# Column ranges of the split fp32r matmuls: aligned starts for the full-length projections, packed operands and even halves for the FFN down projection

A Trainium2 kernel in raw Bass, reviewed for correctness before it was run.

## The reference

~~~python
import math
import jax, jax.numpy as jnp
from jax import lax
import numpy as np
D_MODEL = 1024
BATCH = 1
SEQ = 512
DEPTH = 1
DEC_BATCH = 8
DEC_SEQ = 8
PAST_LEN = 4096
PAGE_SIZE = 128
N_META = 16
D_LRU = 1024
LRU_BLOCKS = 16
LRU_BW = D_LRU // LRU_BLOCKS
LRU_CONV = 4
LRU_C = 8.0
ML_HEADS = 4
D_ML = 1024
ML_DH = D_ML // ML_HEADS
MLSTM_CHUNK = 64
D_FF = 2816
FFN_CONV = 3
N_IN = D_LRU + 4 * D_ML + 2 * ML_HEADS + 2 * D_MODEL
EPS = 1e-6
kernel_name = "hawk_mlstm_parallel_gated_convffn_step"
def rms_norm(x, g):
    xf = x.astype(jnp.float32)
    out = xf * lax.rsqrt(jnp.mean(xf * xf, axis=-1, keepdims=True) + EPS)
    return (out * g.astype(jnp.float32)).astype(x.dtype)
def causal_dwconv(u, buf, w, b):
    L = u.shape[1]
    W = w.shape[0]
    full = jnp.concatenate([buf.astype(u.dtype), u], axis=1)
    out = b + sum(full[:, j:j + L] * w[j] for j in range(W))
    return out, full[:, L:]
def rg_lru(x, h0, w_r, b_r, w_i, b_i, lam):
    B, L, C = x.shape
    xb = x.reshape(B, L, LRU_BLOCKS, LRU_BW)
    r = jax.nn.sigmoid(jnp.einsum('blnc,ncd->blnd', xb, w_r).reshape(B, L, C) + b_r)
    i = jax.nn.sigmoid(jnp.einsum('blnc,ncd->blnd', xb, w_i).reshape(B, L, C) + b_i)
    log_a = -LRU_C * r.astype(jnp.float32) * jax.nn.softplus(-lam.astype(jnp.float32))
    a = jnp.exp(log_a)
    inp = jnp.sqrt(-jnp.expm1(2.0 * log_a)) * (i * x).astype(jnp.float32)
    def step(h, t):
        a_t, u_t = t
        h = a_t * h + u_t
        return h, h
    h_last, hs = lax.scan(step, h0.astype(jnp.float32),
                          (jnp.swapaxes(a, 0, 1), jnp.swapaxes(inp, 0, 1)))
    return jnp.swapaxes(hs, 0, 1).astype(x.dtype), h_last
def mlstm_chunk(carry, inp):
    C, n, m = carry
    q, k, v, ig, lf = inp
    L = q.shape[2]
    b = jnp.cumsum(lf, axis=-1)
    causal = jnp.tril(jnp.ones((L, L), dtype=bool))
    dmat = jnp.where(causal, b[..., :, None] - b[..., None, :] + ig[..., None, :], -jnp.inf)
    inter = b + m[..., None]
    m_t = jnp.maximum(jnp.max(dmat, axis=-1), inter)
    w = jnp.exp(dmat - m_t[..., None])
    s = jnp.einsum('bhtd,bhsd->bhts', q, k) * w
    e_int = jnp.exp(inter - m_t)
    num = jnp.einsum('bhts,bhsv->bhtv', s, v) + e_int[..., None] * jnp.einsum('bhtd,bhdv->bhtv', q, C)
    den = jnp.sum(s, axis=-1) + e_int * jnp.einsum('bhtd,bhd->bht', q, n)
    h = num / jnp.maximum(jnp.abs(den), jnp.exp(-m_t))[..., None]
    bL = b[..., -1]
    g = bL[..., None] - b + ig
    m_new = jnp.maximum(bL + m, jnp.max(g, axis=-1))
    decay = jnp.exp(bL + m - m_new)
    wk = jnp.exp(g - m_new[..., None])
    C_new = decay[..., None, None] * C + jnp.einsum('bhs,bhsd,bhsv->bhdv', wk, k, v)
    n_new = decay[..., None] * n + jnp.einsum('bhs,bhsd->bhd', wk, k)
    return (C_new, n_new, m_new), h
def mlstm_seq(q, k, v, ig, lf, C, n, m, lead):
    B, H, Ltot, _ = q.shape
    carry = (C, n, m)
    outs = []
    if lead > 0:
        carry, h0 = mlstm_chunk(carry, (q[:, :, :lead], k[:, :, :lead], v[:, :, :lead],
                                        ig[:, :, :lead], lf[:, :, :lead]))
        outs.append(h0)
    T = Ltot - lead
    cs = math.gcd(T, MLSTM_CHUNK)
    nc = T // cs
    def to_chunks(a):
        a = a[:, :, lead:]
        a = a.reshape(a.shape[:2] + (nc, cs) + a.shape[3:])
        return jnp.moveaxis(a, 2, 0)
    carry, hs = lax.scan(mlstm_chunk, carry,
                         (to_chunks(q), to_chunks(k), to_chunks(v), to_chunks(ig), to_chunks(lf)))
    hs = jnp.moveaxis(hs, 0, 2).reshape(B, H, T, v.shape[-1])
    outs.append(hs)
    return jnp.concatenate(outs, axis=2), carry
def conv_ffn(xn, buf, w_up, cw, cb, w_down):
    up = xn @ w_up
    upc, new_buf = causal_dwconv(up, buf, cw, cb)
    val, gate = jnp.split(upc, 2, axis=-1)
    return (jax.nn.gelu(gate) * val) @ w_down, new_buf
def block(x, lead, st, lp):
    lru_conv_buf, lru_h, C, n, m, ffn_buf = st
    sdt = lru_h.dtype
    B, L, _ = x.shape
    xn = rms_norm(x, lp['norm1_g'])
    z = xn @ lp['w_in'] + lp['b_in']
    sizes = [D_LRU, D_ML, D_ML, D_ML, D_ML, ML_HEADS, ML_HEADS, D_MODEL]
    u, q, k, v, o, ipre, fpre, ga, gb = jnp.split(z, np.cumsum(sizes).tolist(), axis=-1)
    uc, new_lru_conv = causal_dwconv(u, lru_conv_buf, lp['lru_conv_w'], lp['lru_conv_b'])
    ha, new_lru_h = rg_lru(uc, lru_h, lp['lru_w_r'], lp['lru_b_r'], lp['lru_w_i'], lp['lru_b_i'], lp['lru_lambda'])
    def heads(a):
        return a.reshape(B, L, ML_HEADS, ML_DH).transpose(0, 2, 1, 3).astype(jnp.float32)
    qh = heads(q) * (ML_DH ** -0.5)
    kh = heads(k)
    vh = heads(v)
    ig = ipre.astype(jnp.float32).transpose(0, 2, 1)
    lf = jax.nn.log_sigmoid(fpre.astype(jnp.float32)).transpose(0, 2, 1)
    hb, (Cn, nn_, mn) = mlstm_seq(qh, kh, vh, ig, lf, C.astype(jnp.float32), n.astype(jnp.float32),
                                  m.astype(jnp.float32), lead)
    hb = hb.transpose(0, 2, 1, 3)
    hb = hb * lax.rsqrt(jnp.mean(hb * hb, axis=-1, keepdims=True) + EPS)
    hb = (hb.reshape(B, L, D_ML) * lp['mlstm_head_g'].astype(jnp.float32)).astype(x.dtype) * jax.nn.sigmoid(o)
    merged = jax.nn.sigmoid(ga) * (ha @ lp['w_branch_a']) + jax.nn.sigmoid(gb) * (hb @ lp['w_branch_b'])
    x = x + merged @ lp['w_out']
    f, new_ffn = conv_ffn(rms_norm(x, lp['norm2_g']), ffn_buf, lp['w_up'], lp['ffn_conv_w'],
                          lp['ffn_conv_b'], lp['w_down'])
    x = x + f
    return x, (new_lru_conv.astype(sdt), new_lru_h.astype(sdt), Cn.astype(sdt), nn_.astype(sdt),
               mn.astype(sdt), new_ffn.astype(sdt))
def setup_inputs(seed: int = 0) -> dict:
    key = jax.random.key(seed)
    ks = jax.random.split(key, 32)
    def nrm(k, shape, s):
        return jax.random.normal(k, shape, jnp.float32) * s
    f_off = D_LRU + 4 * D_ML + ML_HEADS
    b_in = nrm(ks[11], (DEPTH, N_IN), 0.01)
    b_in = b_in.at[:, f_off:f_off + ML_HEADS].add(jnp.linspace(3.0, 6.0, ML_HEADS))
    a0 = jax.random.uniform(ks[18], (DEPTH, D_LRU), jnp.float32, minval=0.9, maxval=0.999)
    s0 = a0 ** (1.0 / LRU_C)
    lru_lambda = jnp.log(s0) - jnp.log1p(-s0)
    return {
        "x_prompt": nrm(ks[0], (BATCH, SEQ, D_MODEL), 1.0),
        "x_sample": nrm(ks[1], (DEC_BATCH, DEC_SEQ, D_MODEL), 1.0),
        "state_lru_conv": nrm(ks[2], (DEPTH, DEC_BATCH, LRU_CONV - 1, D_LRU), 1.0),
        "state_lru_h": nrm(ks[3], (DEPTH, DEC_BATCH, D_LRU), 0.5),
        "state_mlstm_C": nrm(ks[4], (DEPTH, DEC_BATCH, ML_HEADS, ML_DH, ML_DH), 0.05),
        "state_mlstm_n": nrm(ks[5], (DEPTH, DEC_BATCH, ML_HEADS, ML_DH), 0.05),
        "state_mlstm_m": nrm(ks[6], (DEPTH, DEC_BATCH, ML_HEADS), 1.0),
        "state_ffn_conv": nrm(ks[7], (DEPTH, DEC_BATCH, FFN_CONV - 1, 2 * D_FF), 1.0),
        "meta_tokens": nrm(ks[8], (N_META, D_MODEL), 1.0),
        "norm1_g": 1.0 + nrm(ks[9], (DEPTH, D_MODEL), 0.02),
        "w_in": nrm(ks[10], (DEPTH, D_MODEL, N_IN), D_MODEL ** -0.5),
        "b_in": b_in,
        "lru_conv_w": nrm(ks[12], (DEPTH, LRU_CONV, D_LRU), LRU_CONV ** -0.5),
        "lru_conv_b": nrm(ks[13], (DEPTH, D_LRU), 0.01),
        "lru_w_r": nrm(ks[14], (DEPTH, LRU_BLOCKS, LRU_BW, LRU_BW), LRU_BW ** -0.5),
        "lru_b_r": nrm(ks[15], (DEPTH, D_LRU), 0.01),
        "lru_w_i": nrm(ks[16], (DEPTH, LRU_BLOCKS, LRU_BW, LRU_BW), LRU_BW ** -0.5),
        "lru_b_i": nrm(ks[17], (DEPTH, D_LRU), 0.01),
        "lru_lambda": lru_lambda,
        "mlstm_head_g": 1.0 + nrm(ks[19], (DEPTH, D_ML), 0.02),
        "w_branch_a": nrm(ks[20], (DEPTH, D_LRU, D_MODEL), D_LRU ** -0.5),
        "w_branch_b": nrm(ks[21], (DEPTH, D_ML, D_MODEL), D_ML ** -0.5),
        "w_out": nrm(ks[22], (DEPTH, D_MODEL, D_MODEL), D_MODEL ** -0.5),
        "norm2_g": 1.0 + nrm(ks[23], (DEPTH, D_MODEL), 0.02),
        "w_up": nrm(ks[24], (DEPTH, D_MODEL, 2 * D_FF), D_MODEL ** -0.5),
        "ffn_conv_w": nrm(ks[25], (DEPTH, FFN_CONV, 2 * D_FF), FFN_CONV ** -0.5),
        "ffn_conv_b": nrm(ks[26], (DEPTH, 2 * D_FF), 0.01),
        "w_down": nrm(ks[27], (DEPTH, D_FF, D_MODEL), D_FF ** -0.5),
        "final_g": 1.0 + nrm(ks[28], (D_MODEL,), 0.02),
    }
def reference(x_prompt, x_sample, state_lru_conv, state_lru_h, state_mlstm_C, state_mlstm_n,
              state_mlstm_m, state_ffn_conv, meta_tokens, norm1_g, w_in, b_in, lru_conv_w, lru_conv_b,
              lru_w_r, lru_b_r, lru_w_i, lru_b_i, lru_lambda, mlstm_head_g, w_branch_a, w_branch_b,
              w_out, norm2_g, w_up, ffn_conv_w, ffn_conv_b, w_down, final_g):
    dt = x_prompt.dtype
    bp = x_prompt.shape[0]
    meta = jnp.broadcast_to(meta_tokens[None].astype(dt), (bp, N_META, D_MODEL))
    xp = jnp.concatenate([meta, x_prompt], axis=1)
    xs = x_sample
    new_p = []
    new_s = []
    for l in range(DEPTH):
        lp = {
            'norm1_g': norm1_g[l], 'w_in': w_in[l], 'b_in': b_in[l],
            'lru_conv_w': lru_conv_w[l], 'lru_conv_b': lru_conv_b[l],
            'lru_w_r': lru_w_r[l], 'lru_b_r': lru_b_r[l], 'lru_w_i': lru_w_i[l], 'lru_b_i': lru_b_i[l],
            'lru_lambda': lru_lambda[l], 'mlstm_head_g': mlstm_head_g[l],
            'w_branch_a': w_branch_a[l], 'w_branch_b': w_branch_b[l], 'w_out': w_out[l],
            'norm2_g': norm2_g[l], 'w_up': w_up[l], 'ffn_conv_w': ffn_conv_w[l],
            'ffn_conv_b': ffn_conv_b[l], 'w_down': w_down[l],
        }
        zero = (jnp.zeros((bp, LRU_CONV - 1, D_LRU), dt), jnp.zeros((bp, D_LRU), dt),
                jnp.zeros((bp, ML_HEADS, ML_DH, ML_DH), dt), jnp.zeros((bp, ML_HEADS, ML_DH), dt),
                jnp.zeros((bp, ML_HEADS), dt), jnp.zeros((bp, FFN_CONV - 1, 2 * D_FF), dt))
        xp, sp = block(xp, N_META, zero, lp)
        xs, ss = block(xs, 0, (state_lru_conv[l], state_lru_h[l], state_mlstm_C[l], state_mlstm_n[l],
                               state_mlstm_m[l], state_ffn_conv[l]), lp)
        new_p.append(sp)
        new_s.append(ss)
    def stk(lst, i):
        return jnp.stack([t[i] for t in lst], axis=0)
    y_prompt = rms_norm(xp[:, N_META:], final_g)
    y_sample = rms_norm(xs, final_g)
    return (y_prompt, y_sample,
            stk(new_p, 0), stk(new_p, 1), stk(new_p, 2), stk(new_p, 3), stk(new_p, 4), stk(new_p, 5),
            stk(new_s, 0), stk(new_s, 1), stk(new_s, 2), stk(new_s, 3), stk(new_s, 4), stk(new_s, 5))
_drawn_inputs = setup_inputs
def setup_inputs(seed=0):
    import zlib
    import numpy as np
    out = dict(_drawn_inputs(seed))
    spreads = {}
    factors = {'state_mlstm_n': 3.005,
     'lru_b_r': 23.396,
     'lru_b_i': 8.0,
     'mlstm_head_g': 8.0,
     'norm2_g': 2.866,
     'ffn_conv_b': 7.805,
     'final_g': 7.474}
    for name, (base, spread) in spreads.items():
        noise = np.random.default_rng([zlib.crc32(name.encode()), seed]).standard_normal(out[name].shape)
        drawn = base * np.exp(spread * noise) if base else spread * noise
        out[name] = __import__('jax').numpy.asarray(drawn.astype(out[name].dtype))
    for name, factor in factors.items():
        out[name] = (out[name] * factor).astype(out[name].dtype)
    return out
~~~

## The kernel before

This version passed the check below.

Parts that the change does not touch are left out, as marked.

~~~python
import numpy as np
import concourse.bass as bass
from concourse import mybir
from contextlib import ExitStack
F32 = mybir.dt.float32
F32R = mybir.dt.float32r
ALU = mybir.AluOpType
ACT = mybir.ActivationFunctionType
AX = mybir.AxisListType
ds = bass.ds
D = 1024
P = 128
KT = D // P
SEQ, META = 512, 16
TP = SEQ + META
NB, LS = 8, 8
T = TP + NB * LS
M0 = META - 2
HALF = M0 + 2 * P
BEGIN = 512 - HALF
TD = T - META
TT = -(-T // P)
LAST = T - (TT - 1) * P
TAIL = LAST - NB * LS
NS = NB + 1
HEADS, DH = 4, 256
LW, FW = 4, 3
FF = 2816
UPT = 2 * FF // P
HK = FF // P // 2
BW = 64
EPS = 1e-6
LRU_C = 8.0
LSE_TERMS = 8
LSE_MID = 3
NEG = -1.0e30
D_MAX = 1.0e22
COL_I = D + 4 * D
COL_F = COL_I + HEADS
COL_GA = COL_F + HEADS
COL_GB = COL_GA + D
C_N1, C_N2, C_BIN, C_BGA, C_BGB, C_CW, C_CB, C_BR, C_BI = 0, 8, 16, 56, 64, 72, 104, 112, 120
C_LAM, C_HG, C_H0 = 128, 136, 144
C_NS, C_FCB, C_FG = 256, 320, 364
C_FCW = (384, 384 + UPT, 512)
C_LC = (640, 768)
C_FC = 896
NROW = 15
COL_GROUPS = ((0, 8), (8, NROW))
ROWS = [128, 80, 116, 88, 44, 96, 96] + [88] * 8
B_GATE, B_U, B_GA, B_HEAD0, B_WA = 0, 1, 9, 17, 25
B_HEAD = B_WA
B_GB = B_HEAD + 8 * HEADS
B_WB = B_GB + 8
B_OUT = B_WB + 8
B_FFN = B_OUT + 8
B_HALF = 2 * HK + 8
B_END = B_FFN + 2 * B_HALF
T_COLS = 0
T_XN = 1
XN = 16
T_COLS2 = T_XN + XN
T_GATE = T_COLS2 + 2
T_U = T_GATE + 1
T_GA = T_U + 8
T_HEAD0 = T_GA + 8
SPLIT = 2 * P
GATE_W = 32 + HEADS
# ... lines 69 to 71 left out
PARTS = (1, 2, 0, 3)
TILES, T_NEXT = {}, T_HEAD0
for h_ in range(-1, HEADS):
# ... lines 75 to 84 left out
    if h_ < 0:
        T_WA = T_NEXT
        T_NEXT += 8
LRU_TURN = (3, 6, 9, 11, 13, 15, 17, 19)
LRU_EXP = (4, 7, 10, 12, 14, 16, 18, 20)
LRU_ROOT = (5, 8, 12, 14, 16, 18, 21, 21)
LRU_SPLIT = (6, 9, 13, 15, 17, 19, 22, 23)
LRU_SWAP = (0, 6, 7, 9, 12, 14, 16, 18)
U0 = LW - 1
US = U0 + TP
UGR = LW - 1 + LS
UW = US + UGR * NB
UN = UW - (LW - 1)
UH = UN // 2
# ... lines 99 to 104 left out
TW = TT * P
PAIR = 2 * LS
VW = DH + 1
ORDER = (0, 2, 4, 6, 1, 3, 5, 7)
NKW, NZ = TT + 2, TT + NB
C_SLOTS = NB
def z_of_keys(kappa):
    h, j = divmod(kappa, NKW)
    return NZ * h + (j + 1 if j < TT else TT + 4 * (j - TT + 1))
T_WB = T_NEXT
T_OUT = T_WB + 8
T_FFN = T_OUT + 8
T_FIN = T_FFN + 2 * B_HALF
FC_SET = P // 18
FC = -(-UPT // FC_SET)
TB = 4 * T
SLOT = 4 * HK * P
WS = P + 16
GROW = 640
LINE = 256
SHIFT = 192
UP0 = FW - 1
US0 = UP0 + SEQ
UG = FW - 1 + LS
UW_F = US0 + UG * NS
CV_N = SEQ + UG * NB
FFN_SLOTS = 4
def ffn_tile(h, idx):
    return T_FFN + B_HALF * h + idx
def ffn_bank(n):
    h, idx = divmod(n, B_HALF)
# ... lines 136 to 144 left out
class Chain:
# ... lines 146 to 156 left out
    def loop(self, first, last, per, body):
# ... lines 158 to 163 left out
        self.base, self.n = 0, start + per * (last - first)
def grouped(ap, g):
    return ap.rearrange("p (b l) -> p b l", l=g)
def windows(ap):
    return bass.AP(ap.tensor, ap.offset, [ap.ap[0], [PAIR, 4], [1, 2 * PAIR]])
def late_pairs(ap):
    return grouped(ap, 2 * PAIR)[:, :, PAIR:2 * PAIR]
N0 = TP + PAIR
def flat(ap):
    return ap.rearrange("p o t -> p (o t)")
def hybrid_layer(nc, a, o):
    w_in, b_in = a["w_in"][0], a["b_in"][0]
    ctx = ExitStack()
    with ctx:
# ... lines 178 to 180 left out
        def sem(name):
            return ctx.enter_context(nc.semaphore(name))
        o_a = 6 * SLOT
        o_c = o_a + 16 * TB + LINE
        o_b = o_c + 8 * TB
        o_h = o_b + 8 * TB
        o_p = o_h + 85568
        stage = sb("stage", [P, 2, HK * P], 0)
        whi = sb("whi", [P, 2, HK * P], 2 * SLOT, F32R)
        wlo = sb("wlo", [P, 2, HK * P], 4 * SLOT, F32R)
        def shifted(name, off):
            return sb(name, [P, 8 * T + 2], off, F32R)[:, 2:].rearrange("p (k t) -> p k t", t=T)
        ulast = stage[:, 0, D:D + 8 * 27].rearrange("p (f n) -> p f n", n=27)
        hlast = stage[:, 0, D + 224:D + 224 + 72].rearrange("p (b f) -> p b f", f=8)
        xh = shifted("xh", o_a + SHIFT)
        xl = shifted("xl", o_a + SHIFT + 8 * TB)
        merged = sb("merged", [P, 8, T], o_c)
        hb = sb("hb", [P, 8, T], o_b)
        gs = sb("gate_scratch", [HEADS, 6, T], o_b)
        sq_tok = [sb(f"sq_tok{j}", [P, D], o_b + 4 * D * j) for j in range(2)]
        resid = sb("resid", [P, 8, T], o_b)
        x_raw = sb("x_raw", [P, 8, T], o_c)
        diag = [sb(f"rms_diag{i}", [P, P], o_b + 8 * D + 512 * i) for i in range(TT)]
        xn_full = [sb(f"xn_full{i}", [P, T - SPLIT], o_b + 8 * D + 512 * TT + 4 * (T - SPLIT) * i) for i in range(6)]
        assert 8 * D + 512 * TT + 24 * (T - SPLIT) <= 8 * TB
        x_tok = sb("x_tok", [P, TT, D], o_h)
        rrow = sb("rms_row", [P, T], o_h + 4 * D * TT)
        SB = 6 * TB + 10272 + 384
# ... lines 209 to 251 left out
        qn = sb("q_n", [P, 2, P], end[0])
        pt = sb("p_t", [P, P], end[1])
        nsq = sb("num_sq", [P, DH], end[1] + 512)
        kw = [sb(f"k_w{s}", [P, DH], end[2 + s]) for s in range(3)]
        n_rows = sb("n_rows", [72, P], end[0] + 1024)
        mask = sb("mask", [P, 2, P], end[5])
        gbs = sb("sig_gb", [P, 8, T], o_h)
        mh = shifted("mh", o_h + SB + LINE - 96)
        ml = shifted("ml", o_h + SB + LINE - 96 + 8 * TB)
        xsq = sb("x_sq", [P, 2, T], o_c)
        rbc = sb("rstd", [P, T], o_c + 2 * TB)
        fout = sb("f_out", [18 * FC_SET, FC, P], o_c + 3 * TB)
        gh = sb("gh", [P, HK, GROW], o_h, F32R)
        gl = sb("gl", [P, HK, GROW], o_h + 4 * HK * GROW, F32R)
        r = o_h + 8 * HK * GROW
        up = sb("up", [P, 2, UW_F], r)
        cv = sb("conv", [P, 2, CV_N + 4], r + 8 * UW_F)
        r += 8 * UW_F + 8 * (CV_N + 4)
        flast = sb("f_last", [P, UPT, 18], r)
        pr = sb("product", [P, TD], o_c + 3 * TB + 8 * D)
        whi3 = sb("whi_third", [P, HK * P], o_p - 2 * SLOT - 64, F32R)
        wlo3 = sb("wlo_third", [P, HK * P], o_p - SLOT - 64, F32R)
        assert r + 72 * UPT <= o_p - 2 * SLOT - 64
        gate_in_w = stage[:, 0, D + 296:D + 296 + 8 * KT].rearrange("p (k c) -> p k c", c=8)
        ghi, glo = whi3[:, 0:KT * GATE_W], wlo3[:, 0:KT * GATE_W]
        def gate_columns(ap):
            return bass.AP(ap.tensor, ap.offset, [ap.ap[0], [GATE_W, KT], [32, 2], [1, HEADS]])
        def spaced(w):
            return w[:, 0:KT * WS].rearrange("p (k m) -> p k m", m=WS)[:, :, 0:P]
        def packed(ap):
            return ap.rearrange("p (k m) -> p k m", m=P)
        def ffn_weight(i):
# ... lines 284 to 312 left out
        adram = nc.dram_tensor("decay_rows", [HEADS, TW], F32, kind="Internal").ap()
        xdram = nc.dram_tensor("x_turned", [P, 8 * T], F32, kind="Internal").ap()
        edram = nc.dram_tensor("inter_rows", [HEADS, T], F32, kind="Internal").ap()
        ring = ctx.enter_context(nc.psum_tensor("ring", [P, 2, 2, 512], F32))
        bank = ctx.enter_context(nc.psum_tensor("bank", [P, 4, 512], F32))
        wide = [ring[:, s].rearrange("p h t -> p (h t)") for s in range(2)]
        def X(n):
            return bank[:, n % 2, 272:272 + P]
        def Y(n):
            return bank[:, n % 2, 0:VW]
        def NU(n):
            return bank[:, n % 2, 400:432]
        ZP = bank[:, 2:4, 0:VW]
        by = bank[:, 2]
        def bank2(s):
            return bank[:, 2 * s:2 * s + 2].rearrange("p h t -> p (h t)")
        def of(z, t0=0, t1=T):
            return z[:, BEGIN + t0:BEGIN + t1]
        def of_first(z, t0=0, t1=T):
            return z[:, SPLIT + t0:SPLIT + t1]
        def ring_bank(n):
            return ring[:, n % 4 // 2, n % 2]
        def halves(m0):
            return (m0, HALF), (HALF, T)
        def turned(name, h):
            if h:
                return wide[TILES[name, h] % 2]
            return bank2(1 if name == "ltok" else 0)
        def ffn_out(n):
            s = ffn_bank(n)
            return wide[(T_FFN + s) % 2] if s < 2 else bank2(s - 2)
# ... lines 344 to 346 left out
        CUT = 2 * P
# ... lines 348 to 397 left out
        act_step, dve_step, pool_step = sem("act_step"), sem("dve_step"), sem("pool_step")
        def aview(ap):
            return ap.rearrange("(r c) -> r c", c=P)
        block = ctx.enter_context(nc.Block())
        @block.sync
        def _(sp):
            def kview(w, kt_):
                return w.rearrange("(k p) m -> p k m", p=P)
            def load(b, slot, src, c0, k0=0, kn=KT):
                sp.dma_start(stage[:, slot, 0:kn * P].rearrange("p (k m) -> p k m", m=P),
                             src.rearrange("(k p) m -> p k m", p=P)[:, k0:k0 + kn, c0]
# ... lines 409 to 418 left out
            def load_tile(dst, sems, i):
                if i == 0:
                    sp.dma_start(dst[0:META, 0], meta).then_inc(sems[0], 16)
                    sp.dma_start(dst[META:P, 0], xp[0:P - META]).then_inc(sems[0], 16)
                elif i < TT - 1:
                    sp.dma_start(dst[:, i], xp[P * i - META:P * i - META + P]).then_inc(sems[i], 16)
                else:
                    sp.dma_start(dst[0:TAIL, i], xp[SEQ - TAIL:SEQ]).then_inc(sems[i], 16)
# ... lines 427 to 576 left out
            sp.wait_ge(x_spill, 16)
            sp.dma_start(flat(resid[:, :, :]), xdram).then_inc(x2_in, 16)
            with sp.Fori(2, 4) as i:
                for j in range(2):
# ... lines 581 to 620 left out
            for i in range(TT):
                sp.wait_ge(y_act, i + 1)
                sp.wait_ge(y_dve, i + 1)
                if i == 0:
                    sp.dma_start(yp[0:P - META], y[META:P, 0]).then_inc(y_out, 16)
                elif i < TT - 1:
                    sp.dma_start(yp[P * i - META:P * i - META + P], y[:, i]).then_inc(y_out, 16)
                else:
                    sp.dma_start(yp[SEQ - TAIL:SEQ], y[0:TAIL, i]).then_inc(y_out, 16)
                    sp.dma_start(ys, y[TAIL:LAST, i]).then_inc(y_out, 16)
            for s, n in ((lru_out, 4), (m_out, 2), (cp_out, 4), (n_out, 2), (f_out, 2 * FC_SET),
                         (y_out, 6)):
                sp.wait_ge(s, 16 * n)
        @block.gpsimd
        def _(pool):
            st = Chain(pool, pool_step)
            st(pool.memset(ident[:, :], 0.0))
            st(pool.memset(misc[:, :], 1.0))
            st.wait()
            st.link(pool.memset(eps, EPS))
            pool.memset(ones[:, :], 1.0).then_inc(const_done, 1)
            st.link(pool.affine_select(out=ident[:, :], in_=ident[:, :], compare_op=ALU.not_equal, fill=1.0, base=0,
                                  pattern=[[-1, P]], channel_multiplier=1))
            st(pool.memset(ghi.bitcast(F32), 0.0))
            st(pool.memset(glo.bitcast(F32), 0.0))
            st.wait()
            pool.memset(misc[:, 200:201], 0.0).then_inc(const_done, 1)
            st.link(pool.memset(mask[:, :, :], 0.0))
            st.link(pool.affine_select(out=mask[:, :, :], in_=mask[:, :, :], compare_op=ALU.is_ge, fill=NEG, base=0,
                                  pattern=[[0, 2], [1, P]], channel_multiplier=-1))
            st.wait()
            for b in range(NB):
                c0 = 2 * PAIR * (b // 2) + PAIR + LS * (b % 2)
                m = mask[:, 1, c0:c0 + LS]
                st.link(pool.affine_select(out=m, in_=m, compare_op=ALU.is_ge, fill=NEG, base=-c0,
                                      pattern=[[0, LS]], channel_multiplier=1))
# ... lines 657 to 662 left out
            def lo(b, slot, n):
                pool.wait_ge(w_hi, b + 1)
                pool.tensor_tensor(spaced(wlo[:, slot]), packed(stage[:, slot, 0:n]), spaced(whi[:, slot]).bitcast(F32),
                                   ALU.subtract).then_inc(w_lo, 1)
            def los(b0, n, size):
                with pool.Fori(0, n // 2) as i:
                    for j in range(2):
                        lo(b0 + 2 * i + j, (b0 + j) % 2, size)
            def xn_low(n):
                f, t0, t1 = job(n)
                pool.wait_ge(xn_hi, n + 1)
                pool.tensor_tensor(xl[:, f, t0:t1], xn_full[n % 6][:, 0:t1 - t0], xh[:, f, t0:t1].bitcast(F32),
                                   ALU.subtract).then_inc(xn_lo, 1)
            xn_low(0)
            xn_low(1)
            pool.wait_ge(w_hi, 1)
            pool.tensor_tensor(gate_columns(glo), gate_in_w.rearrange("p k (g h) -> p k g h", h=HEADS),
                               gate_columns(ghi).bitcast(F32), ALU.subtract).then_inc(w_lo, 1)
            for n in range(2, 8):
                xn_low(n)
# ... lines 683 to 696 left out
            for i in range(2 * B_HALF):
# ... lines 698 to 703 left out
                else:
                    pool.tensor_tensor(l_, stage[:, b % 2, :], w_.bitcast(F32), ALU.subtract).then_inc(w_lo, 1)
        @block.scalar
        def _(act):
            st = Chain(act, act_step)
            def hi(b, slot, n, t, loaded):
                act.wait_ge(w_loaded[slot], loaded)
                if t is not None:
                    act.wait_ge(tile_done, t)
                act.activation(spaced(whi[:, slot]), packed(stage[:, slot, 0:n]), ACT.Copy).then_inc(w_hi, 1)
            def loads_of(b):
                return 16 * ((b + 1) // 2)
# ... lines 716 to 746 left out
            def raw_copy(n):
                f, t0, t1 = job(n)
                act.wait_ge(tile_done, T_XN + n + 1)
                act.activation(x_raw[:, f, t0:t1], ring_bank(n)[:, 0:t1 - t0], ACT.Copy).then_inc(raw_done, 1)
            def row_copy(part):
                t0, t1 = (0, SPLIT) if part == 0 else (SPLIT, T)
                act.wait_ge(rb_psum, part + 1)
                act.activation(rrow[:, t0:t1], bank[:, 3 - part, 0:t1 - t0], ACT.Copy).then_inc(rb_ready, 1)
            def xn_high(n):
                f, t0, t1 = job(n)
                act.wait_ge(tile_evicted, T_XN + n + 1)
                act.activation(xh[:, f, t0:t1], xn_full[n % 6][:, 0:t1 - t0], ACT.Copy).then_inc(xn_hi, 1)
            def columns(t, m0, m1):
                act.wait_ge(tile_done, t + 1)
# ... lines 761 to 769 left out
            act.wait_ge(tile_done, T_COLS + 1)
            act.activation(cols[:, C_N1:C_N1 + 8], ring_bank(3)[:, 0:8], ACT.Copy).then_inc(tile_evicted, 1)
            for n in range(4):
                raw_copy(n)
# ... lines 774 to 924 left out
            for g in range(31):
# ... lines 926 to 942 left out
                elif g == 24:
                    act.wait_ge(lc_done, 1)
                    st(act.activation(conv_out[:, :], bank2(0)[0:27, :], ACT.Copy))
                    act.activation(h_out[:, :], bank2(1)[0:72, 0:P], ACT.Copy).then_inc(lc_ready, 1)
            act.wait_ge(gt_done, 1)
            act.activation(guard, bank[:, 3, 0:4 * TT], ACT.Exp, scale=-1.0).then_inc(guard_ready, 1)
# ... lines 949 to 957 left out
            def hb_split(f):
                act.activation(xh[:, f, M0:], hb[:, f, M0:], ACT.Copy).then_inc(hb_hi, 1)
            def norm_root(h):
                act.wait_ge(var_done, h + 1)
# ... lines 962 to 985 left out
            def wb_pair(i):
                for j in range(2):
# ... lines 988 to 991 left out
                    past()
                    act.activation(flat(mh[:, ds(f, 1), M0:]), flat(merged[:, ds(f, 1), M0:]), ACT.Copy).then_inc(m_hi, 1)
            wb_pair(0)
            act.wait_ge(n_turned, 1)
            act.activation(n_rows[:, :], by[0:72, 0:P], ACT.Copy).then_inc(n_ready, 1)
            wb_pair(1)
            with act.Fori(2, 4) as i:
                wb_pair(i)
            def ffn_hi(i):
# ... lines 1001 to 1004 left out
                if i % B_HALF < 2 * HK:
                    act.activation(spaced(ffn_weight(i)[0]), packed(stage[:, b % 2, 0:D]), ACT.Copy).then_inc(w_hi, 1)
                else:
                    act.activation(ffn_weight(i)[0], stage[:, b % 2, :], ACT.Copy).then_inc(w_hi, 1)
            def out_pair(i, final=False):
                for j in range(2):
# ... lines 1011 to 1019 left out
                    act.activation(flat(xh[:, ds(f, 1), M0:]), flat(resid[:, ds(f, 1), M0:]), ACT.Copy,
                                   scale=cols[:, ds(f + C_N2, 1)]).then_inc(x2_hi, 1)
                    act.activation(xsq[:, j, M0:], flat(resid[:, ds(f, 1), M0:]), ACT.Square).then_inc(xsq_done, 1)
            with act.Fori(0, 3) as i:
                out_pair(i)
            out_pair(3, final=True)
            def rms_root():
                act.wait_ge(ssum_done, 1)
                act.activation(rbc[:, M0:], of(bank2(0), M0), ACT.Sqrt, scale=1.0 / D, bias=eps).then_inc(frms, 1)
            rms_root()
            ffn_hi(2)
            for h in range(2):
                i0 = B_HALF * h
                def gelu(k_):
                    act.wait_ge(gate_conv, HK * h + k_ + 1)
                    act.activation(cv[:, 1, 0:CV_N], cv[:, 1, 0:CV_N], ACT.Gelu_apprx_tanh).then_inc(gelu_done, 1)
                def product_hi(k_):
                    act.wait_ge(prod_done, HK * h + k_ + 1)
                    act.activation(gh[:, k_, META - M0:T - M0], pr[:, :], ACT.Copy).then_inc(g_hi, 1)
                for k_ in range(HK):
                    if h or k_:
                        ffn_hi(i0 + 2 * k_ + 2)
                    if k_:
                        gelu(k_ - 1)
                    ffn_hi(i0 + 2 * k_ + 3)
                    if k_:
                        product_hi(k_ - 1)
                gelu(HK - 1)
                ffn_hi(i0 + 2 * HK + 2)
                product_hi(HK - 1)
                if h == 0:
# ... lines 1051 to 1082 left out
            for n, (t0, t1) in enumerate(((META, CUT), (CUT, T))):
                act.wait_ge(fin_first, n + 1)
                act.activation(fsq[2][:, t0:t1], resid[:, 7, t0:t1], ACT.Square).then_inc(fin_sq, 1)
            def root(n):
                i0, i1 = (0, 2) if n == 0 else (2, TT)
# ... lines 1088 to 1099 left out
        def _(dve):
            st = Chain(dve, dve_step)
            stt, ts, tt, cpy = dve.scalar_tensor_tensor, dve.tensor_scalar, dve.tensor_tensor, dve.tensor_copy
            def mul_add(out, in0, scalar, in1, op0=ALU.mult, op1=ALU.add):
                return stt(out=out, in0=in0, scalar=scalar, in1=in1, op0=op0, op1=op1)
            def square_tile(i, count):
# ... lines 1106 to 1112 left out
            def rms_diag(i, roots):
                n = P if i < TT - 1 else LAST
                dve.wait_ge(rms_done, roots)
                st.link(dve.reciprocal(rms[0:n, i:i + 1], rms[0:n, i:i + 1]))
                ts(diag[i][0:n, 0:n], ident[0:n, 0:n], rms[0:n, i:i + 1], None, ALU.mult).then_inc(diag_done, 1)
            def xn_scaled(n):
                f, t0, t1 = job(n)
# ... lines 1120 to 1148 left out
            dve.wait_ge(w_lo, 1)
            tt(spaced(wlo[:, 1]), packed(stage[:, 1, 0:D]), spaced(whi[:, 1]).bitcast(F32), ALU.subtract).then_inc(w_lo, 1)
            xn_scaled(8)
            xn_scaled(9)
# ... lines 1153 to 1182 left out
            def lru_rates():
                L_ = cols[:, C_LAM:C_LAM + 8]
# ... lines 1185 to 1189 left out
                st.link(tt(lam[4], lam[4], lam[1], ALU.add))
                ts(negc, lam[4], -LRU_C, None, ALU.mult).then_inc(negc_ready, 1)
                st(cpy(nst[:, 1:NS, :], cols[:, C_NS:C_NS + 64].rearrange("p (b n) -> p b n", n=8)))
            def conv(f):
# ... lines 1194 to 1274 left out
            def gates_inter():
                A, M = yy, s4
# ... lines 1277 to 1351 left out
            for h in range(HEADS):
# ... lines 1353 to 1378 left out
                for c in range(TT):
# ... lines 1380 to 1386 left out
                    def keys(j, wcol):
                        kappa = NKW * h + j
                        if kappa >= 3:
                            dve.wait_ge(z_done, z_of_keys(kappa - 3))
                        ts(kw[kappa % 3][:, :], kt[s][:, c], wcol, None, ALU.mult).then_inc(kw_done, 1)
                    def update_prompt():
                        dve.wait_ge(z_done, kap + 1)
# ... lines 1394 to 1437 left out
                    dve.wait_ge(sq_done, n + 1)
                    mul_add(rtok, nss, 1.0 / DH, ng, ALU.mult, ALU.add).then_inc(var_done, 1)
                    for idx in range(4):
                        update_sample(idx)
                    dve.wait_ge(root_done, h + 1)
                    st.link(dve.reciprocal(rtok, rtok))
                    for i in range(TT):
                        ts(nt[:, i, 0:DH], nt[:, i, 0:DH], rtok[:, i:i + 1], None, ALU.mult).then_inc(nt_scaled, 1)
                    for idx in range(4, 8):
                        update_sample(idx)
# ... lines 1448 to 1464 left out
            dve.wait_ge(w_lo, b)
            tt(spaced(wlo[:, b % 2]), packed(stage[:, b % 2, 0:D]), spaced(whi[:, b % 2]).bitcast(F32), ALU.subtract).then_inc(w_lo, 1)
            def wb_pair(i):
                for j in range(2):
# ... lines 1469 to 1471 left out
                    dve.wait_ge(tile_evicted, t)
                    tt(flat(g_), of(wide[(T_WB + j) % 2], M0), flat(g_), ALU.mult).then_inc(tile_evicted, 1)
                    dve.wait_ge(tile_evicted, t + 1)
                    tt(flat(m_), flat(m_), flat(g_), ALU.add).then_inc(m_done, 1)
                    dve.wait_ge(m_hi, f + 1)
                    tt(flat(ml[:, ds(f, 1), M0:]), flat(m_), flat(mh[:, ds(f, 1), M0:]).bitcast(F32), ALU.subtract
# ... lines 1478 to 1485 left out
            def out_pair(i):
                for j in range(2):
                    f, t = 2 * i + j, T_OUT + 2 * i + j
                    r_ = resid[:, ds(f, 1), M0:]
                    dve.wait_ge(tile_done, t + 1)
                    tt(flat(r_), of(wide[(T_OUT + j) % 2], M0), flat(r_), ALU.add).then_inc(tile_evicted, 1)
                    dve.wait_ge(x2_hi, f + 1)
                    mul_add(flat(xl[:, ds(f, 1), M0:]), flat(r_), cols[:, ds(f + C_N2, 1)],
                            flat(xh[:, ds(f, 1), M0:]).bitcast(F32), ALU.mult, ALU.subtract).then_inc(x2_lo, 1)
                    dve.wait_ge(xsq_done, f + 1)
                    st.wait()
                    st(tt(rbc[:, M0:], rbc[:, M0:], xsq[:, j, M0:], ALU.add))
            st(dve.memset(rbc[:, :], 0.0))
            st.loop(0, 4, 2, out_pair)
            st.wait()
            dve.memset(misc[:, 204:205], 0.0).then_inc(sq_sum, 1)
            dve.wait_ge(frms, 1)
            dve.reciprocal(rbc[:, M0:], rbc[:, M0:]).then_inc(rbc_done, 1)
            dve.wait_ge(rbc_done, 1)
            def accumulate(m):
                dve.wait_ge(fin_sq, m + 1)
                if m > 1:
                    dve.wait_ge(fin_acc, m - 1)
                tt(facc[:, META:T], facc[:, META:T], fsq[1 + m % 2][:, META:T], ALU.add).then_inc(fin_acc, 1)
            for g_ in (gh, gl):
                st(dve.memset(g_[:, :, 0:META - M0].bitcast(F32), 0.0))
            hist = cols[:, C_FC:C_FC + P * NB].rearrange("p (b c) -> p b c", c=P)
            for h in range(2):
                def evict_up(k_, j):
                    idx = 2 * k_ + j
                    t, ft = ffn_tile(h, idx), k_ + HK * h + UPT // 2 * j
                    z, U = ffn_out(B_HALF * h + idx), up[:, j]
                    dve.wait_ge(tile_done, t + 1)
                    st(tt(grouped(U[:, US0:UW_F - UG], UG)[:, :, FW - 1:], grouped(of(z, TP), LS),
                          grouped(rbc[:, TP:T], LS), ALU.mult))
                    tt(U[:, 0:US0], of(z, M0, TP), rbc[:, M0:TP], ALU.mult).then_inc(tile_evicted, 1)
                    st(cpy(grouped(U[:, US0:UW_F - UG], UG)[:, :, 0:FW - 1], hist[:, :, ft:ft + UPT + 1:UPT]))
                    dve.wait_ge(tile_evicted, t + 1)
# ... lines 1524 to 1536 left out
                    else:
                        st(ins)
                def product(k_):
                    dve.wait_ge(gelu_done, HK * h + k_ + 1)
                    if k_ or h:
                        dve.wait_ge(g_lo, HK * h + k_)
                    st.wait()
                    st(tt(grouped(pr[:, SEQ:TD], LS), grouped(cv[:, 0, US0:US0 + UG * NB], UG)[:, :, 0:LS],
                          grouped(cv[:, 1, US0:US0 + UG * NB], UG)[:, :, 0:LS], ALU.mult))
                    tt(pr[:, 0:SEQ], cv[:, 0, 0:SEQ], cv[:, 1, 0:SEQ], ALU.mult).then_inc(prod_done, 1)
                def product_lo(k_):
                    dve.wait_ge(g_hi, HK * h + k_ + 1)
                    tt(gl[:, k_, META - M0:T - M0], pr[:, :], gh[:, k_, META - M0:T - M0].bitcast(F32), ALU.subtract).then_inc(g_lo, 1)
                if h:
                    dve.wait_ge(tile_done, T_FFN + B_HALF)
                for k_ in range(HK):
                    evict_up(k_, 0)
                    if k_:
                        product(k_ - 1)
                        st.wait()
                        dve.wait_ge(prod_done, HK * h + k_)
                    conv(k_, 0)
                    if k_:
                        product_lo(k_ - 1)
                    evict_up(k_, 1)
                    conv(k_, 1)
                product(HK - 1)
                product_lo(HK - 1)
                for m in range(8):
                    t, r_, z = ffn_tile(h, 2 * HK + m), resid[:, m, META:], ffn_out(B_HALF * h + 2 * HK + m)
                    if h and m == 7:
                        break
                    dve.wait_ge(tile_done, t + 1)
                    tt(r_, of(z, META), r_, ALU.add).then_inc(tile_evicted, 1)
                    if h and m == 0:
                        for b_ in (facc, fsq[2], f7):
                            st(dve.memset(b_[:, 0:META], 0.0))
                            st(dve.memset(b_[:, T:TW], 0.0))
                        st.wait()
                    if h and m >= 2:
                        accumulate(m - 1)
            accumulate(6)
            dve.wait_ge(tile_done, t + 1)
            for t0, t1 in ((META, CUT), (CUT, T)):
                tt(resid[:, 7, t0:t1], of(z, t0, t1), resid[:, 7, t0:t1], ALU.add).then_inc(fin_first, 1)
            for n, (t0, t1) in enumerate(((META, CUT), (CUT, T))):
                dve.wait_ge(fin_first, n + 1)
                ts(f7[:, t0:t1], resid[:, 7, t0:t1], cols[:, C_FG + 7:C_FG + 8], None, ALU.mult).then_inc(fin_last, 1)
            dve.wait_ge(fin_sq, 9)
            dve.wait_ge(fin_acc, 6)
            tt(facc[:, CUT:T], facc[:, CUT:T], fsq[2][:, CUT:T], ALU.add).then_inc(fin_acc, 1)
            def inverse(n):
                i0, i1 = (0, 2) if n == 0 else (2, TT)
                dve.wait_ge(fin_root, n + 1)
                dve.reciprocal(rmsf[:, i0:i1], rmsf[:, i0:i1]).then_inc(fin_rms, 1)
            inverse(0)
            for i in range(TT):
# ... lines 1594 to 1597 left out
                dve.wait_ge(fin_turned, i + 1)
                ts(y[0:n, i, 512:], final[i][0:n, 512:], rmsf[0:n, i:i + 1], None, ALU.mult).then_inc(y_dve, 1)
        @block.tensor
        def _(pe):
            def begin(t):
                if not isinstance(t, int) or t >= 2:
                    pe.wait_ge(tile_evicted, t - 1)
            def split_product(z, slot, kn, xh_, xl_, wait_k=None, ks=None, weight=None, m0=0):
                wh, wl = weight or (whi[:, slot], wlo[:, slot])
                for kk in ks or range(kn):
                    if wait_k:
                        wait_k(kk)
                    for m, (w, x) in enumerate(((wh, xh_), (wh, xl_), (wl, xh_))):
                        for t0, t1 in halves(m0):
                            last = pe.matmul(of(z, t0, t1), w[:, kk * WS:kk * WS + P], x[:, kk, t0:t1],
                                             start=kk == 0 and m == 0, stop=kk == kn - 1 and m == 2)
                return last
            def gemm(b, t, bslot, tslot, kn, xh_, xl_, wait_k=None, m0=M0, free=None):
                pe.wait_ge(w_lo, b + 1)
                if free is None:
                    begin(t)
                else:
                    pe.wait_ge(tile_evicted, free)
                split_product(wide[tslot], bslot, kn, xh_, xl_, wait_k, m0=m0).then_inc(tile_done, 1)
            pe.wait_ge(const_done, 2)
            pe.wait_ge(n1_in, 16)
            pe.transpose(ring_bank(3)[:, 0:8], rows[0:8, 0, :], ident[0:8, 0:8]).then_inc(tile_done, 1)
# ... lines 1625 to 1633 left out
            def turn(n, tiles):
# ... lines 1635 to 1640 left out
                return last
            def part_step(z, M, step, wh, wl, kk, part):
                f, t0, t1 = job(8 * part + kk)
                pe.wait_ge(xn_lo_b if part else xn_lo, kk + 1)
# ... lines 1645 to 1719 left out
            def lru_gates(p):
# ... lines 1721 to 1734 left out
                A, B = slice(0, BW), slice(BW, P)
# ... lines 1736 to 1742 left out
            for g in range(1, 16):
                if g in LRU_TURN:
                    lru_gates(LRU_TURN.index(g))
                gemm(B_U + g, T_U + g, (B_U + g) % 2, (T_U + g) % 2, KT, xh, xl, m0=0 if g < 8 else M0,
                     free=T_COLS2 + 1 if g == 1 else None)
            def fill(h, n, ks=range(KT)):
                b, t = (B_HEAD if h else B_HEAD0) + 8 * h + n, TILES["proj", h, n]
                if ks[0] == 0:
# ... lines 1751 to 1760 left out
            def chunk(src, jj, c):
                return src[:, jj, P * c:P * c + P]
            def tokens(z, src, chunks, at=0):
                for c in chunks:
                    for jj in range(2):
# ... lines 1766 to 1929 left out
            for f in range(2):
                gemm(B_WB + f, T_WB + f, (B_WB + f) % 2, (T_WB + f) % 2, KT, xh, xl,
                     None if f else lambda kk: pe.wait_ge(hb_lo, kk + 1))
            pe.wait_ge(z_evicted, NZ * HEADS)
            pe.wait_ge(y_evicted, 5 * HEADS)
# ... lines 1935 to 1940 left out
            for f in range(8):
                gemm(B_OUT + f, T_OUT + f, (B_OUT + f) % 2, (T_OUT + f) % 2, KT, mh, ml,
                     None if f else lambda kk: pe.wait_ge(m_lo, kk + 1))
            def x2_arrived(kk):
                pe.wait_ge(x2_lo, kk + 1)
# ... lines 1946 to 1948 left out
                        last = pe.matmul(of(bank2(0), t0, t1), ones[:, :], rbc[:, t0:t1],
                                         start=True, stop=True)
                    last.then_inc(ssum_done, 1)
            def ffn_begin(n):
                pe.wait_ge(w_lo, B_FFN + n + 1)
                before = ffn_before(n)
                if before is not None:
                    pe.wait_ge(tile_evicted, before + 1)
                elif ffn_bank(n) < 2:
                    pe.wait_ge(tile_evicted, T_FFN + n - 1)
                else:
                    pe.wait_ge(frms, 1)
            def ffn_steps(n, kn, xh_, xl_, ks, wait_k=None, step=WS, at=0):
                w, l, z = *ffn_weight(n), ffn_out(n)
                for kk in ks:
                    if wait_k:
                        wait_k(kk)
                    for m, (w_, x_) in enumerate(((w, xh_), (w, xl_), (l, xh_))):
                        for t0, t1 in halves(M0):
                            last = pe.matmul(of(z, t0, t1), w_[:, kk * step:kk * step + P], x_[:, kk, t0 - at:t1 - at],
                                             start=kk == 0 and m == 0, stop=kk == kn - 1 and m == 2)
                return last
            for h in range(2):
                n0 = B_HALF * h
                for idx in range(2 * HK):
                    ffn_begin(n0 + idx)
                    ffn_steps(n0 + idx, KT, xh, xl, range(KT), x2_arrived if n0 + idx == 0 else None
                              ).then_inc(tile_done, 1)
                d0 = n0 + 2 * HK
                def arrived(kk):
                    pe.wait_ge(g_lo, HK * h + kk + 1)
                def down_steps(m, ks, wait_k=None):
                    return ffn_steps(d0 + m, HK, gh, gl, ks, wait_k, P, M0)
                for m in range(2):
                    ffn_begin(d0 + m)
                    down_steps(m, range(HK - 1), None if m else arrived)
                for m in range(2):
                    down_steps(m, [HK - 1], None if m else arrived).then_inc(tile_done, 1)
                for m in range(2, 8):
                    ffn_begin(d0 + m)
                    down_steps(m, range(HK)).then_inc(tile_done, 1)
                    if h and m == 2:
                        pe.wait_ge(tile_evicted, T_FFN + d0 + 1)
                        for n in range(FC):
                            ft, w_ = FC_SET * n, 18 * min(FC_SET, UPT - FC_SET * n)
# ... lines 1994 to 2020 left out
            sums(facc, range(2, TT)).then_inc(fin_sum, 1)
            pe.wait_ge(fin_first, 2)
            pe.wait_ge(fin_last, 2)
            turns(2, range(8)).then_inc(fin_turned, 1)
# ... lines 2025 to 2029 left out
_INS = ["x_prompt", "x_sample", "state_lru_conv", "state_lru_h", "state_mlstm_C", "state_mlstm_n",
# ... lines 2031 to 2033 left out
_OUTS = [("y_prompt", (1, SEQ, D)), ("y_sample", (NB, LS, D)),
# ... lines 2035 to 2038 left out
def kernel(**inputs):
# ... lines 2040 to 2043 left out
    for name in _INS:
        x = np.ascontiguousarray(inputs[name])
        arrays[f"in_{name}"] = x
        a[name] = nc.dram_tensor(f"in_{name}", x.shape, mybir.dt.from_np(x.dtype), kind="ExternalInput").ap()
    for name, shape in _OUTS:
        o[name] = nc.dram_tensor(f"out_{name}", shape, F32, kind="ExternalOutput").ap()
# ... lines 2050 to 2053 left out
~~~

## The change

The full-length projections start their first half two columns early, so that the moving operand and the PSUM output both begin on a 64-byte boundary. The two extra products land in columns that no eviction reads. The FFN down projection drops the two padding columns it used to compute: `gh` and `gl` become dense `[P, HK, TD]` tiles, their zeroing goes away, and the 576 real columns are split 280/296 around the bank boundary through `of_down`. The smaller tiles also move `up`, `cv` and `flast` down.

~~~diff
--- before.py
+++ after.py
@@ -17,8 +17,9 @@
 T = TP + NB * LS
 M0 = META - 2
 HALF = M0 + 2 * P
 BEGIN = 512 - HALF
+HALF_D = T // 2
 TD = T - META
 TT = -(-T // P)
 LAST = T - (TT - 1) * P
 TAIL = LAST - NB * LS
@@ -119,9 +120,8 @@
 FC = -(-UPT // FC_SET)
 TB = 4 * T
 SLOT = 4 * HK * P
 WS = P + 16
-GROW = 640
 LINE = 256
 SHIFT = 192
 UP0 = FW - 1
 US0 = UP0 + SEQ
@@ -189,8 +189,10 @@
         whi = sb("whi", [P, 2, HK * P], 2 * SLOT, F32R)
         wlo = sb("wlo", [P, 2, HK * P], 4 * SLOT, F32R)
         def shifted(name, off):
             return sb(name, [P, 8 * T + 2], off, F32R)[:, 2:].rearrange("p (k t) -> p k t", t=T)
+        def early(x, kk, t1):
+            return bass.AP(x.tensor, x.offset + T * kk - 2, [x.ap[0], [1, t1 + 2]])
         ulast = stage[:, 0, D:D + 8 * 27].rearrange("p (f n) -> p f n", n=27)
         hlast = stage[:, 0, D + 224:D + 224 + 72].rearrange("p (b f) -> p b f", f=8)
         xh = shifted("xh", o_a + SHIFT)
         xl = shifted("xl", o_a + SHIFT + 8 * TB)
@@ -260,11 +262,11 @@
         ml = shifted("ml", o_h + SB + LINE - 96 + 8 * TB)
         xsq = sb("x_sq", [P, 2, T], o_c)
         rbc = sb("rstd", [P, T], o_c + 2 * TB)
         fout = sb("f_out", [18 * FC_SET, FC, P], o_c + 3 * TB)
-        gh = sb("gh", [P, HK, GROW], o_h, F32R)
-        gl = sb("gl", [P, HK, GROW], o_h + 4 * HK * GROW, F32R)
-        r = o_h + 8 * HK * GROW
+        gh = sb("gh", [P, HK, TD], o_h, F32R)
+        gl = sb("gl", [P, HK, TD], o_h + HK * TB, F32R)
+        r = o_h + 2 * HK * TB
         up = sb("up", [P, 2, UW_F], r)
         cv = sb("conv", [P, 2, CV_N + 4], r + 8 * UW_F)
         r += 8 * UW_F + 8 * (CV_N + 4)
         flast = sb("f_last", [P, UPT, 18], r)
@@ -327,8 +329,10 @@
         def bank2(s):
             return bank[:, 2 * s:2 * s + 2].rearrange("p h t -> p (h t)")
         def of(z, t0=0, t1=T):
             return z[:, BEGIN + t0:BEGIN + t1]
+        def of_down(z, t0, t1=T):
+            return z[:, 512 - HALF_D + t0:512 - HALF_D + t1]
         def of_first(z, t0=0, t1=T):
             return z[:, SPLIT + t0:SPLIT + t1]
         def ring_bank(n):
             return ring[:, n % 4 // 2, n % 2]
@@ -640,8 +644,9 @@
             st.link(pool.memset(eps, EPS))
             pool.memset(ones[:, :], 1.0).then_inc(const_done, 1)
             st.link(pool.affine_select(out=ident[:, :], in_=ident[:, :], compare_op=ALU.not_equal, fill=1.0, base=0,
                                   pattern=[[-1, P]], channel_multiplier=1))
+            st(pool.memset(bass.AP(xh.tensor, xh.offset - 2, [xh.ap[0], [1, 2]]).bitcast(F32), 0.0))
             st(pool.memset(ghi.bitcast(F32), 0.0))
             st(pool.memset(glo.bitcast(F32), 0.0))
             st.wait()
             pool.memset(misc[:, 200:201], 0.0).then_inc(const_done, 1)
@@ -1034,9 +1039,9 @@
                     act.wait_ge(gate_conv, HK * h + k_ + 1)
                     act.activation(cv[:, 1, 0:CV_N], cv[:, 1, 0:CV_N], ACT.Gelu_apprx_tanh).then_inc(gelu_done, 1)
                 def product_hi(k_):
                     act.wait_ge(prod_done, HK * h + k_ + 1)
-                    act.activation(gh[:, k_, META - M0:T - M0], pr[:, :], ACT.Copy).then_inc(g_hi, 1)
+                    act.activation(gh[:, k_], pr[:, :], ACT.Copy).then_inc(g_hi, 1)
                 for k_ in range(HK):
                     if h or k_:
                         ffn_hi(i0 + 2 * k_ + 2)
                     if k_:
@@ -1506,10 +1511,8 @@
                 dve.wait_ge(fin_sq, m + 1)
                 if m > 1:
                     dve.wait_ge(fin_acc, m - 1)
                 tt(facc[:, META:T], facc[:, META:T], fsq[1 + m % 2][:, META:T], ALU.add).then_inc(fin_acc, 1)
-            for g_ in (gh, gl):
-                st(dve.memset(g_[:, :, 0:META - M0].bitcast(F32), 0.0))
             hist = cols[:, C_FC:C_FC + P * NB].rearrange("p (b c) -> p b c", c=P)
             for h in range(2):
                 def evict_up(k_, j):
                     idx = 2 * k_ + j
@@ -1545,9 +1548,9 @@
                           grouped(cv[:, 1, US0:US0 + UG * NB], UG)[:, :, 0:LS], ALU.mult))
                     tt(pr[:, 0:SEQ], cv[:, 0, 0:SEQ], cv[:, 1, 0:SEQ], ALU.mult).then_inc(prod_done, 1)
                 def product_lo(k_):
                     dve.wait_ge(g_hi, HK * h + k_ + 1)
-                    tt(gl[:, k_, META - M0:T - M0], pr[:, :], gh[:, k_, META - M0:T - M0].bitcast(F32), ALU.subtract).then_inc(g_lo, 1)
+                    tt(gl[:, k_], pr[:, :], gh[:, k_].bitcast(F32), ALU.subtract).then_inc(g_lo, 1)
                 if h:
                     dve.wait_ge(tile_done, T_FFN + B_HALF)
                 for k_ in range(HK):
                     evict_up(k_, 0)
@@ -1566,9 +1569,9 @@
                     t, r_, z = ffn_tile(h, 2 * HK + m), resid[:, m, META:], ffn_out(B_HALF * h + 2 * HK + m)
                     if h and m == 7:
                         break
                     dve.wait_ge(tile_done, t + 1)
-                    tt(r_, of(z, META), r_, ALU.add).then_inc(tile_evicted, 1)
+                    tt(r_, of_down(z, META), r_, ALU.add).then_inc(tile_evicted, 1)
                     if h and m == 0:
                         for b_ in (facc, fsq[2], f7):
                             st(dve.memset(b_[:, 0:META], 0.0))
                             st(dve.memset(b_[:, T:TW], 0.0))
@@ -1577,9 +1580,9 @@
                         accumulate(m - 1)
             accumulate(6)
             dve.wait_ge(tile_done, t + 1)
             for t0, t1 in ((META, CUT), (CUT, T)):
-                tt(resid[:, 7, t0:t1], of(z, t0, t1), resid[:, 7, t0:t1], ALU.add).then_inc(fin_first, 1)
+                tt(resid[:, 7, t0:t1], of_down(z, t0, t1), resid[:, 7, t0:t1], ALU.add).then_inc(fin_first, 1)
             for n, (t0, t1) in enumerate(((META, CUT), (CUT, T))):
                 dve.wait_ge(fin_first, n + 1)
                 ts(f7[:, t0:t1], resid[:, 7, t0:t1], cols[:, C_FG + 7:C_FG + 8], None, ALU.mult).then_inc(fin_last, 1)
             dve.wait_ge(fin_sq, 9)
@@ -1608,9 +1611,10 @@
                     if wait_k:
                         wait_k(kk)
                     for m, (w, x) in enumerate(((wh, xh_), (wh, xl_), (wl, xh_))):
                         for t0, t1 in halves(m0):
-                            last = pe.matmul(of(z, t0, t1), w[:, kk * WS:kk * WS + P], x[:, kk, t0:t1],
+                            x_ = x[:, kk, t0:t1] if t0 else early(x, kk, t1)
+                            last = pe.matmul(of(z, t0 or -2, t1), w[:, kk * WS:kk * WS + P], x_,
                                              start=kk == 0 and m == 0, stop=kk == kn - 1 and m == 2)
                 return last
             def gemm(b, t, bslot, tslot, kn, xh_, xl_, wait_k=None, m0=M0, free=None):
                 pe.wait_ge(w_lo, b + 1)
@@ -1957,16 +1961,16 @@
                 elif ffn_bank(n) < 2:
                     pe.wait_ge(tile_evicted, T_FFN + n - 1)
                 else:
                     pe.wait_ge(frms, 1)
-            def ffn_steps(n, kn, xh_, xl_, ks, wait_k=None, step=WS, at=0):
+            def ffn_steps(n, kn, xh_, xl_, ks, wait_k=None, step=WS, at=0, out=of, parts=halves(M0)):
                 w, l, z = *ffn_weight(n), ffn_out(n)
                 for kk in ks:
                     if wait_k:
                         wait_k(kk)
                     for m, (w_, x_) in enumerate(((w, xh_), (w, xl_), (l, xh_))):
-                        for t0, t1 in halves(M0):
-                            last = pe.matmul(of(z, t0, t1), w_[:, kk * step:kk * step + P], x_[:, kk, t0 - at:t1 - at],
+                        for t0, t1 in parts:
+                            last = pe.matmul(out(z, t0, t1), w_[:, kk * step:kk * step + P], x_[:, kk, t0 - at:t1 - at],
                                              start=kk == 0 and m == 0, stop=kk == kn - 1 and m == 2)
                 return last
             for h in range(2):
                 n0 = B_HALF * h
@@ -1977,9 +1981,9 @@
                 d0 = n0 + 2 * HK
                 def arrived(kk):
                     pe.wait_ge(g_lo, HK * h + kk + 1)
                 def down_steps(m, ks, wait_k=None):
-                    return ffn_steps(d0 + m, HK, gh, gl, ks, wait_k, P, M0)
+                    return ffn_steps(d0 + m, HK, gh, gl, ks, wait_k, P, META, of_down, ((META, HALF_D), (HALF_D, T)))
                 for m in range(2):
                     ffn_begin(d0 + m)
                     down_steps(m, range(HK - 1), None if m else arrived)
                 for m in range(2):
~~~

## The check

The check is the build for the chip, then a run in the instruction-level simulator with its race detector on. The run must end, and the outputs must be finite and agree with the reference within bounds. The ways it can end:

A. it passes
B. a data race: two accesses to the same memory (SBUF, PSUM or DRAM) that nothing orders, a PSUM bank conflict among them
C. a semaphore race: a wait that different increments can meet, or an increment or clear that is not ordered with a wait and can change what the wait sees
D. deadlock or hang: instructions wait on each other for ever, whether the build finds the cycle, the simulator stops, or the run times out
E. NaN or inf turns up in an output or on the way
F. wrong values: finite, but they differ from the reference by more than the check allows
G. a read of memory that was never written or still holds another tile's data, or an access out of bounds
H. the build refuses the kernel: no space, an operand or instruction that the hardware rules do not allow, or a check of the builder such as low-precision accumulation
I. the chip stops the program with an error

## The review, before the run

Constants: T=592, META=16, M0=14, HALF=270, BEGIN=242, HALF_D=296, TD=576, HK=11, TB=2368.

**Early start, indices.** For t0=0, `early(x, kk, t1)` starts at element 2+592·kk−2 and takes 272 elements. `of(z, t0 or -2, t1)` is z[:, 240:512], also 272 columns and inside one bank. For t0=14 or 270 the old path remains.

**Early start, uninitialised reads.** This is the place that deserves the least trust.
- For kk>0 the two extra columns are the tail of block kk−1, which is written data.
- For `xh` at kk=0 they are the padding. The pool now zeroes it before `st.wait()` and the second `const_done` increment, and PE begins with `pe.wait_ge(const_done, 2)`.
- `xl` has no memset. Its tile starts at o_a+192+8·TB, while `xh` has 8T+2 elements and ends at o_a+192+8·TB+8. So the `xl` padding is physically `xh[:, 7, 590:592]`, which is finite once written.
- ACT writes those bytes in the last `xn_high`. The `xl` job for f=7, part 1 follows that write, and PE waits `xn_lo_b` up to 8 in `part_step` before the g=1 `gemm`. The read is therefore ordered.

**Early start, later writes.** `hb_split` overwrites `xh[:, f, M0:]`, including the bytes that `xl` borrows. It must already follow the tiles' reads of the blocks that it overwrites. The `mh`/`ml` calls use the default m0=M0, so their unwritten padding is not read.

**PSUM columns 240 and 241.** The group's first matmul has `start` and covers the same 272 columns as the rest, so nothing accumulates onto stale data. The Trainium skill's PSUM page says a starting matmul clears the bits of its whole bank, so widening the output changes no neighbouring group's flags. Evictions read from 242 up. The same slot was already written from 242 after the same `begin`/`free` waits.

**Down projection, shapes.**
- Moving slices are 0:280 and 280:576.
- Outputs are z[:, 232:512] and z[:, 512:808], each in one bank and below 512 columns.
- DVE reads `of_down(z, META)` = 232:808, 576 columns, matching `resid[:, m, META:]`.
- The last tile reads 232:472 and 472:808, matching 240 and 336 columns of `resid`.
- `gh[:, k_]`, `gl[:, k_]` and `pr` are all 576 wide.
- The positional arguments `P, META, of_down, (...)` match `step, at, out, parts`. The up projection keeps `of` and `halves(M0)`.

**Removed memsets.** They filled tokens 14 and 15 of the FFN operands. No matmul reads those columns now, and product writes fill every row. `Chain` counts its own steps, so removing two `st` calls leaves no fixed target behind.

**SBUF layout.** `gh` takes 25344 bytes in a 26048-byte span, and `gl` runs 26048..51392 from o_h. `up` is 52096..56928, `cv` ends at 61696 and `flast` at 64864, below the 74240 limit. The old span reached 69088.
- `up` now covers part of `ml` (43968..62920). DVE writes `up` only after `tile_done` of the first FFN tile, which PE issues after all `ml` matmuls.
- `flast` past 62920 falls where `cv` used to be written at the first `conv`.
- `n_rows`, still being sent out, must already lie clear of `mh` and `ml`, because those are written around it.

**Semaphores.** No increment or wait on `tile_done`, `tile_evicted`, `g_hi`, `g_lo` or `prod_done` changes. `pool_step` gains one step before its own wait.

**dtypes.** A zero memset through `.bitcast(F32)` on an F32R tile was already accepted for `ghi`. All column counts are even and starts are element-aligned. Extra products never reach an output, so values change only by dropping unused columns.

**Residual doubt.** The elided lines could place a final sum in PSUM columns 232..255 of a down slot, use `GROW`, or call `split_product` with m0=0 on an operand without valid padding. Nothing visible does.

A 0.87, B 0.04, C 0.01, D 0.01, E 0.01, F 0.02, G 0.02, H 0.02, I 0.00
Forecast: A.

## The result

The version read memory that it had not written, or went out of bounds.

~~~text
RuntimeError: Attempt to read data for sbuf tensor xl_53 (id: 10) accessed memory that's potentially conflicting with
  - xh_52 (line 180, 
~~~

## The repair

A later version passed the same check. Against the failing version:

~~~diff
--- before.py
+++ after.py
@@ -188,20 +188,20 @@
         stage = sb("stage", [P, 2, HK * P], 0)
         whi = sb("whi", [P, 2, HK * P], 2 * SLOT, F32R)
         wlo = sb("wlo", [P, 2, HK * P], 4 * SLOT, F32R)
         def shifted(name, off):
             return sb(name, [P, 8 * T + 2], off, F32R)[:, 2:].rearrange("p (k t) -> p k t", t=T)
         def early(x, kk, t1):
             return bass.AP(x.tensor, x.offset + T * kk - 2, [x.ap[0], [1, t1 + 2]])
         ulast = stage[:, 0, D:D + 8 * 27].rearrange("p (f n) -> p f n", n=27)
         hlast = stage[:, 0, D + 224:D + 224 + 72].rearrange("p (b f) -> p b f", f=8)
-        xh = shifted("xh", o_a + SHIFT)
-        xl = shifted("xl", o_a + SHIFT + 8 * TB)
+        x_split = sb("x_split", [P, 16 * T + 2], o_a + SHIFT, F32R)[:, 2:].rearrange("p (k t) -> p k t", t=T)
+        xh, xl = x_split[:, 0:8], x_split[:, 8:16]
         merged = sb("merged", [P, 8, T], o_c)
         hb = sb("hb", [P, 8, T], o_b)
         gs = sb("gate_scratch", [HEADS, 6, T], o_b)
         sq_tok = [sb(f"sq_tok{j}", [P, D], o_b + 4 * D * j) for j in range(2)]
         resid = sb("resid", [P, 8, T], o_b)
         x_raw = sb("x_raw", [P, 8, T], o_c)
         diag = [sb(f"rms_diag{i}", [P, P], o_b + 8 * D + 512 * i) for i in range(TT)]
         xn_full = [sb(f"xn_full{i}", [P, T - SPLIT], o_b + 8 * D + 512 * TT + 4 * (T - SPLIT) * i) for i in range(6)]
         assert 8 * D + 512 * TT + 24 * (T - SPLIT) <= 8 * TB
~~~

## Why

**The fault.** Two lines place two named buffers so that they overlap by eight bytes per partition:

- `xh = shifted("xh", o_a + SHIFT)`
- `xl = shifted("xl", o_a + SHIFT + 8 * TB)`

`shifted` allocates `[P, 8 * T + 2]` elements. With T=592, 8·TB is 18944 bytes and each tensor is 18952 bytes long. So `xh` covers bytes 192 to 19144 from `o_a`, and `xl` covers 19136 to 38088. Elements 0 and 1 of `xl` are the last two elements of `xh`, which are `xh[:, 7, 590:592]`.

Before the change this did no harm. `shifted` returns the view `[:, 2:]`, and no visible line steps back before that view, so no visible line touched those two elements under the name `xl`.

The change adds `early`, which starts at `x.offset + T * kk - 2`. `split_product` uses it for every half with t0=0. For `x_ = xl_` and kk=0 the read begins at element 0 of tensor `xl`. No visible line writes elements 0 and 1 under that name: the new pool memset covers the padding of `xh` only. The last writer of the bytes is the store of `xh` block 7. The simulator finds a read of `xl_53` on bytes that conflict with `xh_52` and stops, which is what the message says.

The first visible call that reaches this is the `gemm` for g=1, since `m0=0 if g < 8`. In it the offending matmul is kk=0, m=1 (`wh` with `xl_`), first half. For m=0 and m=2 at kk=0 the read falls in the zeroed `xh` padding. For kk>0 both operands read the tail of their own previous block.

**The repair.** Both changed lines matter. `x_split` is one tensor of `16 * T + 2` elements, and `xh` and `xl` become its blocks 0 to 7 and 8 to 15. No address moves: `xl` data still starts at byte 19144, and `early(xl, 0, t1)` still reads the bytes of `xh[:, 7, 590:592]`. They now lie in the same tensor as the read, as they already did for every kk>0.

So the repair corrects the declared owner and does not change the data read. That is enough, because the two extra products go to z[:, 240:242], while visible evictions through `of` start at column 242 or later. The `xh` memset still hits the first two elements, now of `x_split`.

The repair leaves the down projection alone: `of_down`, `HALF_D`, dense `gh` and `gl`, the removed memsets and the moved `up`, `cv` and `flast`. Since the later version passed with them, they had no part in the failure. `mh` and `ml` keep the same eight-byte overlap. Their visible `gemm` calls use the default m0=M0, so `early` is not taken there.

A memset of the `xl` padding would not be a sound repair (not run). Done early, it is overwritten through `xh`. Done late, it destroys two tokens of `xh` block 7.

The message is cut off after `xh_52 (line 180, `. It does not give the instruction, the loop trip or the bytes. Those come from the arithmetic above, and left-out calls could reach the read sooner.

## On a chip

Nothing shown suggests harm on a chip: the repaired version reads the same bytes at the same addresses and passes, and the two extra output columns are not read by any visible eviction. This rests on the code and on the repaired simulator run; no chip run is shown. The checker objects to which tensor owns the bytes.

## The review in hindsight

The review found the exact bytes and then dismissed them: "So the `xl` padding is physically `xh[:, 7, 590:592]`, which is finite once written." The next step ended with "The read is therefore ordered."

It asked whether the value was finite and whether a semaphore ordered the write before the read. It assumed that this settled the read. It did not ask whether bytes last written under one tensor name may be read under another. The write is through `xh`, the read is through `xl`, and the only new memset is `bass.AP(xh.tensor, xh.offset - 2, ...)`. The overlap of two separate `sb` allocations, with an access newly reaching into it, was already in the review's own arithmetic and pointed to G.

It called this the place that deserves the least trust, yet gave G 0.02. So it named the cause and chose A. Its checks of the down projection, the SBUF layout and the PSUM columns agree with the repaired run.

## What to carry to other kernels

When a change widens an access to reach padding before or after a view, compute which tensor owns each added byte, and look for a write under that same name. Two overlapping allocations can pass while the overlap is touched under one of the two names alone, as here before the change, and an ordered, finite value does not make a read through the other name acceptable to the simulator. If neighbouring buffers are meant to lend each other bytes, allocate them as one tensor and slice it, as the repair did, and still check that the borrowed reads are ordered and that their values reach no output, because the ownership check no longer covers them.
